# A change to a kernel

A Trainium2 kernel in raw Bass. Each change is traced through the code before it is run; then its result is given, and at the end why.

## The inputs

From the reference program:

~~~python
D_MODEL = 1024
BATCH = 1
SEQ = 1024
DEPTH = 1
CHUNK = 64
Q_BLOCK = 128
EPS = 1e-6
POOL_WIDTH = D_MODEL // 4
POOL_WINDOWS = (2, 4, 8, 16)
POOL_GROUPS = len(POOL_WINDOWS)
POOL_GROUP = POOL_WIDTH // POOL_GROUPS
GLA_WIDTH = D_MODEL // 4
GLA_HEADS = 4
GLA_HEAD_DIM = GLA_WIDTH // GLA_HEADS
GLA_GATE_RANK = 16
GLA_TAU = 16.0
FOX_WIDTH = D_MODEL - POOL_WIDTH - GLA_WIDTH
FOX_HEAD_DIM = 64
FOX_HEADS = FOX_WIDTH // FOX_HEAD_DIM
D_FF = ((-(-8 * D_MODEL // 3)) + 255) // 256 * 256
IN_SIZES = (POOL_WIDTH,
            GLA_WIDTH, GLA_WIDTH, GLA_WIDTH, GLA_WIDTH,
            GLA_GATE_RANK,
            FOX_WIDTH, FOX_WIDTH, FOX_WIDTH,
            FOX_HEADS)
IN_WIDTH = sum(IN_SIZES)
CTX_LEN = 256
GRID_W = 64
N_MIXERS = 3
N_ATTN = (DEPTH + 2) // N_MIXERS
N_FNET = (DEPTH + 1) // N_MIXERS
N_RWKV = DEPTH // N_MIXERS
NORM_EPS = 1e-6
DA_HEADS = 8
DA_HEAD_DIM = D_MODEL // DA_HEADS // 2
ROPE_BASE = 10000.0
SUBLN_EPS = 1e-5
FN_GROUPS = 8
def setup_inputs(seed=0):
    out = dict(first_inputs(seed))
    for name, value in second_inputs(seed + 1).items():
        if name != "x":
            out[name + "_2"] = value
    return out
def setup_inputs(seed=0):
    import zlib
    import numpy as np
    out = dict(_drawn_inputs(seed))
    spreads = {}
    factors = {'ln1': 3.414,
     'b_a': 3.943,
     'gla_gn': 8.0,
     'ln2': 4.226,
     'ln_f': 2.736,
     'ctx_2': 4.021,
     'c_ctx_2': 2.996,
     'norm_gain_2': 8.0,
     'ada_b_2': 3.912,
     'final_gain_2': 7.858,
     'da_lam_q_2': 8.0,
     'da_lam_k_2': 8.0,
     'da_subln_gain_2': 22.206}
    for name, (base, spread) in spreads.items():
        noise = np.random.default_rng([zlib.crc32(name.encode()), seed]).standard_normal(out[name].shape)
        drawn = base * np.exp(spread * noise) if base else spread * noise
        out[name] = jnp.asarray(drawn.astype(out[name].dtype))
    for name, factor in factors.items():
        out[name] = (out[name] * factor).astype(out[name].dtype)
    return out
~~~

## The kernel

This version passes the check below. Parts that the changes do not touch are left out, as marked.

~~~python
import math
from collections import namedtuple
from contextlib import ExitStack
import numpy as np
import concourse.bass as bass
from concourse import mybir
F32 = mybir.dt.float32
F32R = mybir.dt.float32r
U32 = mybir.dt.uint32
ACT = mybir.ActivationFunctionType
ALU = mybir.AluOpType
AX = mybir.AxisListType
P = 128
D = 1024
KT = D // P
SEQ = 1024
# ... lines 17 to 46 left out
def next_place(nc):
    return (nc.sbuf_base + 31) // 32 * 32
# ... lines 49 to 56 left out
        self.wh = self.sb("w_hi", [P, 2, D], F32R)
        at = self.wl_at = nc.sbuf_base
        self.wl = self.sb("w_lo", [P, 2, D], F32R)
        assert nc.sbuf_base - at == 8 * D
        self.wraw = nc.alloc_sbuf_tensor_at("w_whole", [P, 2, D], F32, offset=at)
        self.cols = self.sb("cols_sb", [P, NCOLS], F32)
# ... lines 63 to 68 left out
        self.ps = [self.psum[:, i * 512:(i + 1) * 512] for i in range(8)]
# ... lines 70 to 80 left out
        self.core, self.name, self.stack = core, name, ExitStack()
# ... lines 82 to 90 left out
class Weights:
    def __init__(self, ph, core, bufs, last, pieces, raws=2):
        self.in_place = raws == 0
        self.raw = core.wraw if self.in_place else ph.sb("w_raw", [P, raws, D], F32)
        self.raw_of = [b % max(raws, 1) if raws else b for b in range(2)]
        self.core, self.bufs, self.last, self.pieces = core, bufs, last, pieces
        self.loaded = [ph.sem(f"w_loaded{b}") for b in range(2)]
        self.hi = [ph.sem(f"w_hi{b}") for b in range(2)]
        self.lo = [ph.sem(f"w_lo{b}") for b in range(2)]
        self.piece_done = ph.sem("piece_done")
# ... lines 101 to 104 left out
    def load(self, sync, i, c, src):
# ... lines 106 to 116 left out
        sync.dma_start(self.raw[:, self.raw_of[b], :], src).then_inc(self.loaded[b], 16)
    def wait_free(self, eng, i, c):
        b = self.bufs[c]
        before = [x for x in range(c) if self.bufs[x] == b]
        if before:
            eng.wait_ge(self.piece_done, (i + 1) * self.pieces + self.last[before[-1]] + 1)
        else:
            final = [x for x in range(len(self.bufs)) if self.bufs[x] == b][-1]
            eng.wait_ge(self.piece_done, i * self.pieces + self.last[final] + 1)
    def round_hi(self, act, i, c):
        b = self.bufs[c]
        act.wait_ge(self.loaded[b], self.nth(i, c) * 16 + 16)
        if not self.in_place:
            self.wait_free(act, i, c)
        act.activation(self.core.wh[:, b, :], self.raw[:, self.raw_of[b], :], ACT.Copy).then_inc(self.hi[b], 1)
# ... lines 132 to 134 left out
    def subtract_lo(self, pool, i, c):
        b = self.bufs[c]
        pool.wait_ge(self.hi[b], self.nth(i, c) + 1)
        pool.tensor_tensor(self.core.wl[:, b, :], self.raw[:, self.raw_of[b], :], self.core.wh[:, b, :].bitcast(F32),
                           ALU.subtract).then_inc(self.lo[b], 1)
    def start_pieces(self, pe):
        pe.sem_inc(self.piece_done, self.pieces)
# ... lines 142 to 144 left out
    def contract(self, pe, c, out, hi, lo, at, n, k):
        b = self.bufs[c]
        wh, wl = self.core.wh[:, b, k * P:(k + 1) * P], self.core.wl[:, b, k * P:(k + 1) * P]
        rh, rl = hi[:, k, at:at + n], lo[:, k, at:at + n]
        pe.matmul(out, wh, rh, start=(k == 0), stop=False)
        pe.matmul(out, wh, rl, start=False, stop=False)
        last = pe.matmul(out, wl, rh, start=False, stop=(k == KT - 1))
        if k == KT - 1:
            last.then_inc(self.piece_done, 1)
# ... lines 154 to 192 left out
    def __init__(self, ph, core, y, hi, lo, groups, width, gain, bias=None, first_bank=0, slots=None, tmp=None):
        self.core, self.y, self.hi_t, self.lo_t = core, y, hi, lo
# ... lines 195 to 198 left out
        self.hi = ph.sem("h_hi")
        self.lo = ph.sem("h_lo")
        self.tmp_done = ph.sem("h_tmp") if bias else None
        self.tmp = tmp if tmp is not None else ph.sb("h_tmp", [P, 2, width * P], F32) if bias else None
    def pe(self, pe, g, ks=range(KT)):
# ... lines 204 to 213 left out
    def act(self, act, g, ks=range(KT)):
# ... lines 215 to 220 left out
    def dve(self, dve, g, ks=range(KT)):
# ... lines 222 to 236 left out
class MixerWeights:
    FRONT, FRONT_PIECES, PAIR_PIECES = 9, 18, 6
    SOURCE = (0, 3, 4, 5, 6, 7, 8, 9, 10)
    def __init__(self, ph, core, first_raw):
        self.core = core
        self.loaded = [ph.sem(f"w_loaded{b}") for b in range(2)]
        self.hi = [ph.sem(f"w_hi{b}") for b in range(2)]
        self.lo = [ph.sem(f"w_lo{b}") for b in range(2)]
        self.piece_done = ph.sem("piece_done")
        self.first_raw = first_raw
        self.first_loaded, self.half_hi, self.half_lo = (ph.sem(n) for n in ("w_first_loaded", "w_half_hi", "w_half_lo"))
# ... lines 248 to 257 left out
    def behind(self, j):
        return ((0, 13, self.pool_done(1), 9), (1, 10, self.pool_done(3), 10))[j]
    def done(self, i, p):
        return i * self.PAIR_PIECES + self.FRONT_PIECES + p + 1
    def pool_done(self, m):
        return 4 * self.PAIR_PIECES + self.FRONT_PIECES + m + 1
    def load(self, sync, tile, src):
        b, use, free, _ = tile
        if not (isinstance(free, int) and free == 0):
            sync.wait_ge(self.piece_done, free)
        sync.dma_start(self.core.wraw[:, b, :], src).then_inc(self.loaded[b], 16)
    HALVES = (slice(0, HALF), slice(HALF, D))
# ... lines 270 to 281 stand in the diff
                                              (self.half_lo, self.lo[b])):
            pool.wait_ge(ready, count)
            pool.tensor_tensor(self.core.wl[:, b, cols], self.first_raw[:, cols],
# ... lines 285 to 300 stand in the diff
        w = self.core.wh[:, b, :].rearrange("p (k c) -> p k c", k=KT)
        raw = self.core.wraw[:, b, :].rearrange("p (k c) -> p k c", k=KT)
        return w[:, :, 0:self.GATES], w[:, :, self.GATES:P], raw[:, :, 0:self.GATES]
    def round_gates(self, act, tile):
        b, use = tile[:2]
        hi, _, raw = self.gate_parts(b)
        act.wait_ge(self.loaded[b], use * 16 + 16)
        act.activation(hi, raw, ACT.Copy).then_inc(self.hi[b], 1)
    def subtract_gates(self, pool, tile):
        b, use = tile[:2]
        hi, lo, raw = self.gate_parts(b)
        pool.wait_ge(self.hi[b], use + 1)
        pool.tensor_tensor(lo, raw, hi.bitcast(F32), ALU.subtract).then_inc(self.lo[b], 1)
    def contract_gates(self, pe, tile, out, at, k):
# ... lines 315 to 317 left out
        if k == KT - 1:
            last.then_inc(self.piece_done, 1)
# ... lines 320 to 322 left out
    def contract(self, pe, tile, out, at, k):
        b = tile[0]
        wh, wl = self.core.wh[:, b, k * P:(k + 1) * P], self.core.wl[:, b, k * P:(k + 1) * P]
        rh, rl = self.core.hh[:, k, at:at + HALF], self.core.hl[:, k, at:at + HALF]
        pe.matmul(out, wh, rh, start=(k == 0), stop=False)
        pe.matmul(out, wh, rl, start=False, stop=False)
        last = pe.matmul(out, wl, rh, start=False, stop=(k == KT - 1))
        if k == KT - 1:
            last.then_inc(self.piece_done, 1)
def mixers(core, mix, mix_at, gates):
    nc, d, ps = core.nc, core.d, core.ps
    PAIRS, UNITS = 4, 16
    SLOTS, PIECE_BANK, O_BANK, FIRST_BANKS = 32, 7, 6, (6, 7)
    V_BANKS, FIRST_V_BANKS = (7, 3), (6, 3)
    COUNT = [0, 0, 0, 3, 5, 1, 1, 1, 5, 1, 1, 1, 1, 1, 1, 2, 1, 1, 1, 1, 4, 1, 1, 1, 5, 2, 2, 2, 2, 0, 0, 0]
    FIRST_IN_SLOT = {4: 5, 5: 1, 6: 1, 7: 1, 8: 2}
    assert len(COUNT) == SLOTS and sum(COUNT) == 6 * KT
# ... lines 340 to 352 stand in the diff
    HALVES = 2 * len(RowProjection.PARTLY)
    early_before = lambda t: sum(n for slot, n in EARLY_COUNT.items() if slot < t)
    early_units = {t: [(u // 2, u % 2) for u in range(early_before(t), early_before(t + 1))] for t in EARLY_COUNT}
    early_ends = {t: [a for a, n in us if n == 1] for t, us in early_units.items()}
    assert early_before(SLOTS) == 2 * HALVES and len(EARLY_BANK) == HALVES
    with Phase(core, "fox") as ph, Phase(core, "gla") as pg, Phase(core, "gate") as pa, Phase(core, "in") as pi:
        qk_at = next_place(nc)
        qk = GatedScores(ph)
        next_rows = core.next_rows
        v_at = next_place(nc)
        v = ph.sb("v_hi_lo", [P, 2 * SEQ], F32R)
        v_parts = v[:, :].rearrange("p (t q m) -> p t q m", t=NT, q=4)
# ... lines 365 to 370 stand in the diff
        large_at = next_place(nc)
        pe_l = ph.sb("p_large", [P, 4, SEQ], F32)
        pt_at = next_place(nc)
# ... lines 374 to 388 left out
        over = lambda name, shape, at, dt=F32: nc.alloc_sbuf_tensor_at(name, shape, dt, offset=at)
# ... lines 390 to 406 left out
        part = lambda pr, j: qkvg0[:, j, :] if pr == 0 else (qk1[:, 0, :], qk1[:, 1, :], v1[:, :], g1[:, :])[j]
# ... lines 408 to 423 left out
        ws = MixerWeights(ph, core, mix[:, 0, :])
# ... lines 425 to 427 left out
        s_xp = [ph.sem(f"x_again{t}") for t in range(HALVES // 2)]
        s_early_lo, s_early_mm, s_early_sum, s_early_st = (ph.sem(n) for n in ("early_lo", "early_mm", "early_sum", "early_stored"))
        tr = Transposes(pi, core, y, core.hh, core.hl, 2, 4, lambda k: core.cols[:, C_LN1 + k:C_LN1 + k + 1])
# ... lines 431 to 437 left out
        mean_of = lambda t: [t in ts for ts in MEANS].index(True)
# ... lines 439 to 442 left out
        s_f, s_fact, s_spread = pa.sem("f_step"), pa.sem("f_act"), pa.sem("f_spread")
# ... lines 444 to 449 stand in the diff
        s_om, s_oev, s_sm, s_rs, s_y = (pg.sem(n) for n in ("o_mm", "o_act", "squares_mm", "rstd", "y_step"))
        names = ("parts gates_hi gate_rows k_copied consts_r staged q_hi k_hi q_done k_done v_turned v_hi v_done f_rows "
# ... lines 452 to 462 left out
        half = lambda p: slice((p % 2) * HALF, (p % 2 + 1) * HALF)
# ... lines 464 to 469 left out
        with nc.Block() as block:
            @block.sync
            def _(sync):
# ... lines 473 to 505 left out
                sync.wait_ge(s["v_turned"], 2 * PAIRS)
                sync.wait_ge(ws.hi[1], 10)
                sync.dma_start(second_raw, d["w_o"][RowProjection.EARLY[1], :, :]).then_inc(ws.loaded[1], 16)
                ws.load(sync, ws.behind(0), d["w_o"][RowProjection.EARLY[0], :, :])
                sync.wait_ge(ws.piece_done, ws.pool_done(3))
                for n, t in enumerate(RowProjection.PARTLY):
                    sync.dma_start(x_plus[n], d["x"][t, :, :]).then_inc(s_xp[n], 16)
                sync.wait_ge(s["scored"], PAIRS * UNITS)
                for k in RowProjection.LOADED_BEFORE:
                    sync.dma_start(next_rows[:, k, :], d["w_o"][k, :, :]).then_inc(s["w_o_loaded"], 16)
                for n, t in enumerate(RowProjection.PARTLY):
                    sync.wait_ge(s_early_sum, 2 * n + 2)
                    sync.dma_start(d["x_plus"][t, :, :], x_plus[n]).then_inc(s_early_st, 16)
                sync.wait_ge(s_early_st, 16 * len(RowProjection.PARTLY))
                sync.wait_ge(s["w_o_loaded"], 16 * len(RowProjection.LOADED_BEFORE))
            @block.gpsimd
            def _(pool):
# ... lines 523 to 547 left out
                def body(i, more):
                    for slot in range(SLOTS):
# ... lines 550 to 554 left out
                        if not more and slot == 2:
                            ws.subtract_lo(pool, ws.pool(1))
# ... lines 557 to 567 left out
                            lag_sum(0, slot - 8)
                        if slot == 10:
# ... lines 570 to 576 stand in the diff
                        if slot == 19:
                            lag_sum(1, 0)
# ... lines 579 to 586 left out
                pool.dma_start(core.cols[:, :], d["cols"]).then_inc(s_first, 16)
# ... lines 588 to 609 left out
            def _(act):
# ... lines 611 to 621 left out
                def copy(p):
                    act.wait_ge(ws.piece_done, p + 1)
# ... lines 624 to 634 left out
                def absolute():
                    for n in range(4):
                        act.wait_ge(s_lm, n + 1)
                        act.activation(ab[:, n // 2, half(n)], ps[n][:, :], ACT.Abs,
                                       bias=core.cols[:, C_BA + n // 2:C_BA + n // 2 + 1]).then_inc(s_abs, 1)
# ... lines 640 to 686 left out
                def stage(n, p, bank=PIECE_BANK):
                    act.wait_ge(ws.piece_done, ws.done(n, p))
# ... lines 689 to 719 left out
                def pool_copy(m):
                    act.wait_ge(ws.piece_done, ws.pool_done(m))
                    act.activation(u[:, m // 2, half(m)], ps[PIECE_BANK][:, :], ACT.Copy).then_inc(s_u, 1)
                def pool_scale(m):
                    c = m // 2
                    act.wait_ge(s_pm, m + 1)
                    act.activation(mix[:, c, half(m)], ps[MIX_BANK[m]][:, :], ACT.Copy,
                                   scale=core.cols[:, C_POOL + c:C_POOL + c + 1]).then_inc(s_pscaled, 1)
# ... lines 728 to 736 stand in the diff
                        act.wait_ge(ws.piece_done, ws.pool_done(3))
                        act.activation(core.hh[:, k, tokens], mix[:, k, tokens], ACT.Copy).then_inc(s["feat_hi"], 1)
                def body(i, more):
                    for slot in range(SLOTS):
                        h, j = slot // 16, slot % 16
                        if more and slot in (3, 11):
                            ws.round_hi(act, ws.pair(i + 1, (0, 3, 11).index(slot)))
                        if not more and slot == 2:
                            ws.round_hi(act, ws.pool(1))
                        if not more and slot in POOL_COPY:
                            pool_copy(POOL_COPY.index(slot))
                        if not more and slot in POOL_SCALE:
                            pool_scale(POOL_SCALE.index(slot))
# ... lines 750 to 755 left out
                                piece(i + 1, slot)
                            turned(i, h, 0, 0)
# ... lines 758 to 764 stand in the diff
                        if j != 4:
                            piece(i + 1, slot)
# ... lines 767 to 769 left out
                            k_hi(i + 1, slot - 26)
                        if slot == 30:
# ... lines 772 to 780 stand in the diff
                table_of_roots()
                square(0)
# ... lines 783 to 787 left out
                ws.round_hi(act, ws.front(1))
# ... lines 789 to 835 left out
                ws.round_hi(act, ws.pair(0, 1, first=True))
# ... lines 837 to 841 left out
                ws.round_hi(act, ws.pair(0, 2, first=True))
# ... lines 843 to 846 left out
                k_hi(0, 0)
                k_hi(0, 1)
# ... lines 849 to 858 stand in the diff
                first = Steps(dve, s_step)
                f = Steps(dve, s_f)
# ... lines 861 to 866 left out
                def mean(j):
                    on_act = [t for t in MEANS[j] if t in SQUARES_ACT]
                    if on_act:
                        dve.wait_ge(s_ss, SQUARES_ACT.index(on_act[-1]) + 1)
# ... lines 871 to 953 left out
                def gate_rows(i, h):
                    qk.gates_of_queries(dve, h, gates[:, :], sel[:, 2 * i + h, :]).then_inc(s["f_rows"], 1)
# ... lines 956 to 966 left out
                def early_sums(slot):
                    for a in early_ends.get(slot, ()):
                        dve.wait_ge(s_xp[a // 2], 16)
                        dve.wait_ge(s_early_mm, a + 1)
                        dve.tensor_tensor(x_half(a), ps[EARLY_BANK[a]][:, :], x_half(a), ALU.add).then_inc(s_early_sum, 1)
                def maxes(i, h, qb):
                    dve.wait_ge(s["scored"], i * UNITS + h * 8 + qb + 1)
                    at = score_at(qb)
                    dve.tensor_reduce(nm[:, qb % 2:qb % 2 + 1], core.psum[:, at:at + (qb + 1) * P], AX.X, ALU.max,
                                      negate=True).then_inc(s["maxed"], 1)
                def recip(i, h, qb):
                    dve.wait_ge(s["probs"], i * UNITS + h * 8 + qb + 3)
                    dve.reciprocal(rs[:, qb % 2:qb % 2 + 1], rs[:, qb % 2:qb % 2 + 1]).then_inc(s["recips"], 1)
# ... lines 980 to 985 left out
                def output(i, h, g):
                    dve.wait_ge(s["pv_done"], nth_pt(i, h, g, nkt[g] - 1) + 3)
                    r, rest = slice(h * DH, (h + 1) * DH), slice((1 - h) * DH, (2 - h) * DH)
# ... lines 989 to 992 left out
                def last_output(i):
# ... lines 994 to 999 left out
                    for n in range(2):
                        dve.wait_ge(s["o_rest"], i * 4 + 5 + n)
# ... lines 1002 to 1011 stand in the diff
                            if j:
                                recip(i, h, j - 1)
                        if j == 8:
                            recip(i, h, 7)
# ... lines 1016 to 1034 left out
                            k_lo(i + 1, slot - 26)
                        if slot == 30:
# ... lines 1037 to 1042 stand in the diff
                        last_output(i)
                dve.sem_inc(s["pt_lo"], 2)
# ... lines 1045 to 1116 left out
                    k_lo(0, z)
# ... lines 1118 to 1123 stand in the diff
                pe.sem_inc(s["pt_turned"], 12)
                pe.sem_inc(s["pv_done"], 2)
                def project(a, b):
                    for unit in range(a, b):
# ... lines 1128 to 1130 left out
                        if k == 0:
# ... lines 1132 to 1135 left out
                            elif 3 <= p < ws.FRONT_PIECES + 2:
# ... lines 1137 to 1219 left out
                def contract_pool(m, k):
                    if k == 0:
                        if m == 0:
                            ws.wait_half(pe, PAIRS)
# ... lines 1224 to 1227 left out
                        else:
                            pe.wait_ge(s["v_done"], 2 * PAIRS)
# ... lines 1230 to 1236 left out
                def early_product(a, n):
                    k, t, c = RowProjection.EARLY[n], RowProjection.PARTLY[a // 2], a % 2
                    if a == 0:
                        ws.wait_tile(pe, ws.behind(n))
# ... lines 1241 to 1243 left out
                    elif n == 0:
                        before = [b for b in range(a) if EARLY_BANK[b] == EARLY_BANK[a]]
# ... lines 1246 to 1252 stand in the diff
                    if n == 1:
                        last.then_inc(s_early_mm, 1)
# ... lines 1255 to 1263 left out
                def score(i, h, qb):
                    pe.wait_ge(s["probs"], i * UNITS + h * 8 + qb + (-1 if qb in (2, 3) else 1))
                    if qb == 0:
                        pe.wait_ge(s["pt_lo"], nth_pt(i, h, 0, 0) + 1)
                        pe.wait_ge(s["f_rows"], 2 * i + h + 1)
# ... lines 1269 to 1313 left out
                def body(i, more):
# ... lines 1315 to 1317 left out
                    for slot in range(SLOTS):
# ... lines 1319 to 1321 left out
                        if not more and slot in (17, 19):
                            pe.wait_ge(s_pscaled, (17, 19).index(slot) + 1)
# ... lines 1324 to 1327 left out
                        if not more and slot == 21:
                            pe.wait_ge(s_early_sum, EARLY_BANK.index(5) + 1)
# ... lines 1330 to 1421 left out
class RowProjection:
# ... lines 1423 to 1425 left out
    PARTLY = range(4, NT)
    def __init__(self, ph, core, feat, w_src, raw, wh, wl):
        self.core, self.feat, self.w_src, self.raw, self.wh, self.wl = core, feat, w_src, raw, wh, wl
        self.loaded = [ph.sem(f"row_loaded{k}") for k in range(KT)]
# ... lines 1430 to 1432 left out
    def sync(self, sync):
        for k in self.ORDER:
            if k in self.LOADED_BEFORE:
                sync.sem_inc(self.loaded[k], 16)
            else:
                sync.dma_start(self.raw[:, k, :], self.w_src[k, :, :]).then_inc(self.loaded[k], 16)
    def act(self, act):
        for k in self.ORDER:
            if k in self.LATE:
                act.activation(self.core.hh[:, k, :], self.feat[:, k, :], ACT.Copy).then_inc(self.fhi, 1)
            if k not in self.LOADED_BEFORE:
                act.wait_ge(self.loaded[k], 16)
            act.activation(self.wh[:, k, :], self.raw[:, k, :], ACT.Copy).then_inc(self.whi, 1)
    def row_rest(self, eng, k):
        eng.wait_ge(self.whi, self.ORDER.index(k) + 1)
# ... lines 1448 to 1469 left out
    def wait_row(self, pe, k):
        if k in self.ON_DVE:
            pe.wait_ge(self.wlo_dve, self.ON_DVE.index(k) + 1)
        else:
            pe.wait_ge(self.wlo, self.ON_POOL.index(k) + 1)
    def pe_first(self, pe):
# ... lines 1476 to 1480 left out
        for k in rows:
            self.wait_row(pe, k)
            if k in self.LATE:
                pe.wait_ge(self.flo, self.LATE.index(k) + 1)
# ... lines 1485 to 1498 left out
class ModulatedTurn:
    ON_ACT = (1, 3, 6)
    def __init__(self, ph, core, rows, hi, lo, tmp, gain, bias):
        self.core, self.rows, self.hi_t, self.lo_t, self.tmp, self.gain, self.bias = core, rows, hi, lo, tmp, gain, bias
        self.ready, self.turned, self.hi, self.lo, self.whole_act, self.whole_dve = (
            ph.sem(n) for n in ("t_ready", "t_turned", "t_hi", "t_lo", "t_whole_act", "t_whole_dve"))
# ... lines 1505 to 1525 left out
    def dve(self, dve, g, k):
# ... lines 1527 to 1537 left out
        o = slice(g * HALF, (g + 1) * HALF)
        dve.tensor_tensor(self.lo_t[:, k, o], self.tmp[:, n % 2, :], self.hi_t[:, k, o].bitcast(F32), ALU.subtract)\
           .then_inc(self.lo, 1)
class QuadrantProducts:
    ORDER = ("p1", "p6", "p5", "p7", "p2", "p3", "p4")
    FROM_T = {"p5": 1, "p6": 2, "p7": 3, "p4": 4}
    BANK = {"p1": 0, "p2": 0, "p6": 1, "p7": 2, "p4": 2, "p5": 3, "p3": 3}
    FIRST = ("p1", "p6", "p5", "p7")
# ... lines 1546 to 1552 stand in the diff
        slots = {"p1": (80, 82), "p6": (84, 86), "p5": (88, 90), "p7": (92, 94)}
        hi_at = {q: mix_at + 1024 * a for q, (a, _) in slots.items()}
        lo_at = {q: mix_at + 1024 * b for q, (_, b) in slots.items()}
        for n, q in enumerate(("p2", "p3", "p4")):
# ... lines 1557 to 1559 left out
        self.t_raw = {q: place(f"gu_{q}_whole", [P, HALF], lo_at[q]) for q in ("p5", "p6", "p7")}
        self.t_raw["p4"] = place("gu_p4_whole", [P, HALF], mix_at + 120 * 1024)
        self.silu_first = place("gu_silu_first", [P, HALF], mix_at + 122 * 1024)
        self.raw = place("gu_w_next", [P, 2, D], mix_at + 96 * 1024)
# ... lines 1564 to 1585 left out
    def prepared(self, what):
        return self.PREPARED.index(what) + 1
    def load(self, sync, i):
        if not (isinstance(i, int) and i == 1):
            sync.wait_ge(self.s["lo"], self.nth(i - 1, "p3"))
        for c in range(2):
            sync.dma_start(self.raw[:, c, :], self.core.d["w_gu"][2 * i + c, :, :]).then_inc(self.s["loaded"], 16)
    def store_first(self, sync, i):
        if isinstance(i, int) and i == 0:
            sync.wait_ge(self.s["prepared"], self.prepared("hid1"))
        else:
            sync.wait_ge(self.s["summed"], self.summed(i, "hid1"))
        sync.dma_start(self.hid_dram[i, :, 0:HALF], self.hid[:, 0:HALF]).then_inc(self.s["stored1"], 16)
    def store_second(self, sync, i):
        if isinstance(i, int) and i == 0:
            sync.wait_ge(self.s["prepared"], self.prepared("hid2"))
        else:
            sync.wait_ge(self.s["summed"], self.summed(i, "hid2"))
        sync.dma_start(self.hid_dram[i, :, HALF:SEQ], self.hid[:, HALF:SEQ]).then_inc(self.s["stored2"], 16)
    def sums_of_weights(self, dve, i):
        s = self.s
        dve.wait_ge(s["loaded"], 32 * i)
# ... lines 1608 to 1610 left out
        dve.tensor_tensor(self.t_raw["p7"][:, :], self.b22, self.b12, ALU.subtract).then_inc(s["t"], 1)
# ... lines 1612 to 1615 left out
    def round_w(self, act, i, q):
        if q in self.plain:
            act.wait_ge(self.s["loaded"], 32 * i)
# ... lines 1619 to 1622 left out
        if not (isinstance(i, int) and i == 1):
            act.wait_ge(self.s["done"], self.nth(i - 1, q))
        act.activation(self.w_hi[q][:, :], src, ACT.Copy).then_inc(self.s["hi"], 1)
    def rest_w(self, pool, i, q):
        src = self.plain[q] if q in self.plain else self.t_raw[q][:, :]
        pool.wait_ge(self.s["hi"], self.nth(i, q))
# ... lines 1629 to 1635 stand in the diff
        if q == "p2":
            pe.wait_ge(s["evicted"], self.evicted(i, "p1"))
        if q == "p3":
            pe.wait_ge(s["summed"], self.summed(i, "v"))
        if q == "p4":
            pe.wait_ge(s["summed"], self.summed(i, "c22"))
        if not first:
            if q == "p1":
                pe.wait_ge(s["evicted"], self.evicted(i - 1, "silu1"))
            before = {"p6": "u", "p5": "up1", "p7": "c21"}.get(q)
            if before:
                pe.wait_ge(s["summed"], self.summed(i - 1, before))
        out = self.core.ps[self.BANK[q]][:, :]
# ... lines 1649 to 1656 stand in the diff
        last.then_inc(s["done"], 1)
    def copy_p1(self, act, i):
        act.wait_ge(self.s["done"], self.nth(i, "p1"))
        if not (isinstance(i, int) and i == 1):
            act.wait_ge(self.s["summed"], self.summed(i - 1, "c21"))
        act.activation(self.u[:, :], self.core.ps[0][:, :], ACT.Copy).then_inc(self.s["evicted"], 1)
    def silu_of_first(self, act, i):
        act.wait_ge(self.s["done"], self.nth(i, "p2"))
        if not (isinstance(i, int) and i == 1):
            act.wait_ge(self.s["summed"], self.summed(i - 1, "hid1"))
# ... lines 1667 to 1679 left out
    def add_p7(self, dve, i):
        dve.wait_ge(self.s["summed"], self.summed(i, "v"))
        dve.wait_ge(self.s["done"], self.nth(i, "p7"))
        dve.tensor_tensor(self.v[:, :], self.core.ps[2][:, :], self.v[:, :], ALU.add).then_inc(self.s["summed"], 1)
    def first_half(self, dve, i):
        o = self.hid[:, 0:HALF]
        dve.wait_ge(self.s["stored1"], 16 * i)
        dve.wait_ge(self.s["done"], self.nth(i, "p3"))
# ... lines 1688 to 1701 left out
def second_half(core, ph, pg, pd, mix, mix_at, hid, hid_at):
    nc, d, ps = core.nc, core.d, core.ps
# ... lines 1704 to 1707 left out
    over = lambda name, shape, at, dt=F32: nc.alloc_sbuf_tensor_at(name, shape, dt, offset=at)
# ... lines 1709 to 1726 left out
    raw = over("down_w_raw", [P, 2, D], raw_at)
# ... lines 1728 to 1745 left out
    ws = Weights(pg, core, [0, 1], [1, 3], 4, raws=0)
    hid_dram = nc.dram_tensor("kept_hid", (FT, P, SEQ), F32, kind="Internal").ap()
    qp = QuadrantProducts(pg, core, lambda name, shape, at, dt=F32: over(name, shape, at, dt), mix_at, hid_dram)
    token_rows = lambda t: y[:, t, :].rearrange("p (k n) -> p k n", k=KT)
    whole_of = lambda ts, k: y[:, ts, :].rearrange("p t (k n) -> p t k n", k=KT)[:, :, 4 * k:4 * k + 4, :]
    whole11, whole12, whole21, whole22 = (whole_of(slice(4 * t, 4 * t + 4), k) for t in range(2) for k in range(2))
    by_token_tile = lambda ap: ap.rearrange("p k (t n) -> p t k n", t=4)
    s_whole = pg.sem("h_whole")
    s1, s2, s4 = (by_token_tile(qp.s_raw[q][:, :, :]) for q in ("p5", "p6", "p3"))
    s_cond, s_ada, s_ada_done, s_mods, s_gate_st = (pg.sem(n) for n in ("cond", "ada_loaded", "ada_done", "mods", "gate_stored"))
    S_HI_COND, MODS_DONE, GATE_DONE = 5, 2, 3
    s_cx, s_css, s_cms, s_ct, s_chi, s_clo, s_hc_st, s_hc = (
        pg.sem(f"ctx_{n}") for n in ("loaded", "squares_and_root", "means_and_rows", "turned", "hi", "whole_and_lo", "kept",
# ... lines 1759 to 1763 left out
    loaded = [pd.sem(f"w_loaded{b}") for b in range(2)]
# ... lines 1765 to 1786 left out
    def load_feature(sync, g, n, b):
        sync.dma_start(feat[:, b, :], hid_dram[n, :, g * HALF:(g + 1) * HALF]).then_inc(loaded[b], 16)
    def sync_program(sync):
# ... lines 1790 to 1801 left out
        def tile(i, last=False):
# ... lines 1803 to 1806 left out
            if isinstance(i, int) and i == 1:
                sync.wait_ge(qp.s["prepared"], qp.prepared("s3_lo"))
# ... lines 1809 to 1827 left out
        for b in range(2):
            sync.dma_start(raw[:, b, :], d["w_down"][b, :, :]).then_inc(loaded[b], 16)
        sync.wait_ge(qp.s["lo"], qp.nth(LAST_TILE, "p3"))
# ... lines 1831 to 1836 left out
        for g in range(2):
            def body(i, first, last):
# ... lines 1839 to 1841 left out
                for b in range(2):
                    sync.wait_ge(wlo, g * FT + 2 * i + b + 1)
                    sync.dma_start(raw[:, b, :], d["w_down"][2 * i + b, :, :]).then_inc(loaded[b], 16)
# ... lines 1845 to 1871 left out
    def pool_program(pool):
# ... lines 1873 to 1913 left out
        for g in range(2):
            def body(i, first, last):
                for b in range(2):
                    hi, lo = weights(g, first, last, b)
                    pool.wait_ge(whi, g * FT + 2 * i + b + 1)
                    pool.tensor_tensor(lo, raw[:, b, :], hi.bitcast(F32), ALU.subtract).then_inc(wlo, 1)
# ... lines 1920 to 1926 left out
    def weights(g, first, last, b):
        wh, wl = (last_wh, last_wl) if g and last else (first_wh, first_wl) if first and not g else (core.wh, core.wl)
# ... lines 1929 to 1944 left out
    def act_program(act):
# ... lines 1946 to 1957 left out
        def silu(p):
            act.wait_ge(ws.piece_done, first_done(p))
# ... lines 1960 to 1964 left out
        act.wait_ge(qp.s["prepared"], qp.prepared("s2"))
        round_s("p6", qp.s_raw["p6"][:, :, :])
        act.wait_ge(qp.s["prepared"], qp.prepared("s4"))
# ... lines 1968 to 1971 left out
        act.wait_ge(qp.s["prepared"], qp.prepared("s1"))
        round_s("p5", qp.s_raw["p5"][:, :, :])
        qp.round_w(act, 1, "p7")
        act.wait_ge(ws.piece_done, 8)
        act.activation(by_token_tile(qp.a["p7"][0]), whole11, ACT.Copy).then_inc(qp.s["s_hi"], 1)
# ... lines 1977 to 2021 left out
        def first_hi(act):
            act.wait_ge(s_hc_st, 64)
            act.wait_ge(qp.s["done"], qp.nth(LAST_TILE, "p5"))
            for b in range(2):
                act.wait_ge(loaded[b], 32)
                act.activation(weights(0, True, False, b)[0], raw[:, b, :], ACT.Copy).then_inc(whi, 1)
# ... lines 2028 to 2030 left out
        for g in range(2):
            def body(i, first, last):
                for b in range(2):
# ... lines 2034 to 2036 left out
                    act.wait_ge(loaded[b], (g * (FT // 2) + i) * 32 + 32)
                    if not (g and last):
                        act.wait_ge(mm, n + 1)
                    act.activation(weights(g, first, last, b)[0], raw[:, b, :], ACT.Copy).then_inc(whi, 1)
# ... lines 2041 to 2082 left out
    def dve_program(dve):
# ... lines 2084 to 2112 left out
        def gated(p):
            dve.wait_ge(qp.s["evicted"], p + 1)
            dve.wait_ge(ws.piece_done, first_done(p + 2))
            o = qp.hid[:, p * HALF:(p + 1) * HALF]
            dve.tensor_tensor(o, ps[2 + p][:, :], o, ALU.mult).then_inc(qp.s["prepared"], 1)
# ... lines 2118 to 2121 left out
        def sum_of_tokens(behind, out, a, b, op=ALU.subtract):
            dve.wait_ge(qp.s["prepared"], qp.prepared(behind))
            dve.tensor_tensor(out, a, b, op).then_inc(qp.s["prepared"], 1)
        dve.wait_ge(s_st[NT // 2 - 1], 32)
        dve.wait_ge(tr.lo, KT * NT)
        o = slice((NT - 1) * P, NT * P)
        dve.tensor_tensor(token_rows(NT - 1), core.hh[:, :, o].bitcast(F32), core.hl[:, :, o].bitcast(F32), ALU.add)\
           .then_inc(qp.s["prepared"], 1)
        dve.wait_ge(s_whole, NT + 1)
# ... lines 2131 to 2151 stand in the diff
                qp.gate_of_second(dve, i - 1)
                qp.second_half(dve, i - 1)
                if isinstance(i, int) and i == 2:
# ... lines 2155 to 2161 left out
            if isinstance(i, int) and i in TWICE:
# ... lines 2163 to 2235 left out
    def pe_program(pe):
        ws.start_pieces(pe)
        op.pe_first(pe)
        first, second = range(0, 4), range(4, KT)
# ... lines 2240 to 2268 left out
        def tile(i):
            for q in qp.ORDER:
                if isinstance(i, int) and i == 1:
                    if q == "p1":
                        pe.wait_ge(qp.s["evicted"], 1)
                    if q == "p6":
                        pe.wait_ge(qp.s["evicted"], 2)
                        pe.wait_ge(qp.s["prepared"], qp.prepared("s2_lo"))
# ... lines 2277 to 2287 stand in the diff
        pe.wait_ge(s_cms, CTX_ROWS)
        for k in range(KT):
# ... lines 2290 to 2366 left out
class HeadWeights:
# ... lines 2368 to 2370 left out
    def __init__(self, ph, core):
        self.core = core
        self.loaded = [ph.sem(f"w_loaded{b}") for b in range(2)]
        self.hi = [ph.sem(f"w_hi{b}") for b in range(2)]
        self.lo = [ph.sem(f"w_lo{b}") for b in range(2)]
        self.piece_done = ph.sem("piece_done")
# ... lines 2377 to 2382 left out
    def load(self, sync, h, c, src, before):
        if before is not None:
            sync.wait_ge(self.piece_done, before)
        b = self.BUF[c]
        sync.dma_start(self.core.wraw[:, b, :], src).then_inc(self.loaded[b], 16)
    def round_hi(self, act, h, c):
        b = self.BUF[c]
        act.wait_ge(self.loaded[b], self.nth(h, c) * 16 + 16)
        act.activation(self.core.wh[:, b, :], self.core.wraw[:, b, :], ACT.Copy).then_inc(self.hi[b], 1)
    def subtract_lo(self, pool, h, c):
        b = self.BUF[c]
        pool.wait_ge(self.hi[b], self.nth(h, c) + 1)
        pool.tensor_tensor(self.core.wl[:, b, :], self.core.wraw[:, b, :], self.core.wh[:, b, :].bitcast(F32),
                           ALU.subtract).then_inc(self.lo[b], 1)
# ... lines 2397 to 2399 left out
    def contract(self, pe, c, out, hi, lo, at, n, k, own=None):
        b = self.BUF[c]
        wh, wl = own or (self.core.wh[:, b, :], self.core.wl[:, b, :])
        wh, wl = wh[:, k * P:(k + 1) * P], wl[:, k * P:(k + 1) * P]
        rh, rl = hi[:, k, at:at + n], lo[:, k, at:at + n]
        pe.matmul(out, wh, rh, start=(k == 0), stop=False)
        pe.matmul(out, wh, rl, start=False, stop=False)
        last = pe.matmul(out, wl, rh, start=False, stop=(k == KT - 1))
        if k == KT - 1:
            last.then_inc(self.piece_done, 1)
def differential_attention(core, ph, mix_at, lead):
    nc, d, ps, hc = core.nc, core.d, core.ps, lead.hc
# ... lines 2412 to 2417 left out
    TURN_BANK, O_BANK, SS_BANK, VT_BANK = (7, 6, 5), (0, 3), (4, 7), (4, 2, 6)
# ... lines 2419 to 2435 left out
    if True:
# ... lines 2437 to 2452 left out
        rr = ph.sb("recip", [P, 2, 2], F32)
# ... lines 2454 to 2456 left out
        first_raw = {c: place(f"first_{c}_whole", [P, D], 16 + 8 * m + 4) for m, c in enumerate("kz")}
        ws = HeadWeights(ph, core)
# ... lines 2459 to 2485 left out
        s_first_loaded, s_first_hi, s_first_lo = ({c: ph.sem(f"first_{c}_{n}") for c in "kz"} for n in ("loaded", "hi", "lo"))
# ... lines 2487 to 2513 left out
        with nc.Block() as block:
# ... lines 2515 to 2902 left out
            def _(dve):
# ... lines 2904 to 2934 left out
                def maxes(h, qb, z):
                    dve.wait_ge(s[f"score{z}"], h * 8 + qb + 1)
                    dve.tensor_reduce(nm[:, qb % 2, z:z + 1], core.psum[:, 1536 * z:1536 * z + NKEY], AX.X, ALU.max,
                                      negate=True).then_inc(s[f"max{z}"], 1)
# ... lines 2939 to 3340 left out
        core = Core(nc, ctx, d)
# ... lines 3342 to 3435 left out
~~~

## The check

Each version is built for the chip and then run in the instruction-level simulator with its race detector on. The run must end, and the outputs must be finite and agree with the reference within bounds. A version can fail by a data race, a semaphore race, a deadlock, NaN or inf, wrong values, a read of memory that it has not written, or a refusal by the build. The simulator fills memory that was never written with NaN and refuses most reads of bytes that still belong to an earlier tile. The race detector takes semaphore waits and drains, with what follows from them, as order. Queue order serves between TensorE's matmuls and transposes, except in the row-tile case below; on another engine it does not order a compute instruction's write after an earlier compute instruction's read, whatever the distance. It also counts as data races, when nothing orders them, two engines on one PSUM bank and 32-partition quadrant, reads included; two matmuls from different row tiles of one tiling mode into one bank and quadrant; and two Pool instructions in which different Q7 cores both read or both write the same 16 partitions, the cores being counted from each operand's start partition. A wait on an engine's compute instruction covers its earlier compute instructions. Most reads of SBUF or PSUM bytes last written under another tensor's name are refused, padding included.

## Change 1, to the kernel above

~~~diff
--- before.py
+++ after.py
@@ -270,12 +270,13 @@
     def load_first(self, sync, n, src):
         sync.wait_ge(self.lo[0], 2 * n + 3)
         sync.dma_start(self.first_raw, src).then_inc(self.first_loaded, 16)
-    def round_halves(self, act, n):
+    def round_half(self, act, n, z):
         b, use, free, _ = self.pair(n, 0)
-        act.wait_ge(self.first_loaded, n * 16)
-        act.wait_ge(self.piece_done, free)
-        for cols, signal in zip(self.HALVES, (self.half_hi, self.hi[b])):
-            act.activation(self.core.wh[:, b, cols], self.first_raw[:, cols], ACT.Copy).then_inc(signal, 1)
+        if z == 0:
+            act.wait_ge(self.first_loaded, n * 16)
+            act.wait_ge(self.piece_done, free)
+        cols, signal = self.HALVES[z], (self.half_hi, self.hi[b])[z]
+        act.activation(self.core.wh[:, b, cols], self.first_raw[:, cols], ACT.Copy).then_inc(signal, 1)
     def subtract_halves(self, pool, n):
         b, use = self.pair(n, 0)[:2]
         for cols, ready, count, signal in zip(self.HALVES, (self.half_hi, self.hi[b]), (n, use + 1),
@@ -285,16 +286,14 @@
                                self.core.wh[:, b, cols].bitcast(F32), ALU.subtract).then_inc(signal, 1)
     def wait_half(self, pe, n):
         pe.wait_ge(self.half_lo, n)
-    def round_hi(self, act, tile, raw=None):
+    def round_hi(self, act, tile):
         b, use = tile[:2]
         act.wait_ge(self.loaded[b], tile[3] * 16 + 16)
-        raw = self.core.wraw[:, b, :] if raw is None else raw
-        act.activation(self.core.wh[:, b, :], raw, ACT.Copy).then_inc(self.hi[b], 1)
-    def subtract_lo(self, pool, tile, raw=None):
+        act.activation(self.core.wh[:, b, :], self.core.wraw[:, b, :], ACT.Copy).then_inc(self.hi[b], 1)
+    def subtract_lo(self, pool, tile):
         b, use = tile[:2]
         pool.wait_ge(self.hi[b], use + 1)
-        raw = self.core.wraw[:, b, :] if raw is None else raw
-        pool.tensor_tensor(self.core.wl[:, b, :], raw, self.core.wh[:, b, :].bitcast(F32),
+        pool.tensor_tensor(self.core.wl[:, b, :], self.core.wraw[:, b, :], self.core.wh[:, b, :].bitcast(F32),
                            ALU.subtract).then_inc(self.lo[b], 1)
     GATES = DH
     def gate_parts(self, b):
@@ -340,13 +339,13 @@
     units = [[(u // KT, u % KT) for u in range(sum(COUNT[:t]), sum(COUNT[:t + 1]))] for t in range(SLOTS)]
     ends = {t: p for t in range(SLOTS) for p, k in units[t] if k == KT - 1}
     assert len(ends) == 6
-    POOL_COUNT = {3: 4, 4: 4, 5: 3, 6: 3, 7: 2, 8: 6, 9: 2, 10: 2, 11: 2, 12: 1, 13: 1, 14: 1, 15: 1}
+    POOL_COUNT = {3: 4, 4: 4, 5: 4, 6: 4, 7: 2, 8: 4, 9: 2, 10: 2, 11: 2, 12: 1, 13: 1, 14: 1, 15: 1}
     pool_before = lambda t: sum(n for slot, n in POOL_COUNT.items() if slot < t)
     pool_units = {t: [(u // KT, u % KT) for u in range(pool_before(t), pool_before(t + 1))] for t in POOL_COUNT}
     assert pool_before(SLOTS) == 4 * KT
-    POOL_COPY, POOL_MIX, POOL_SCALE = (5, 8, 10, 15), (13, 15, 30, 31), (14, 16, 31, 32)
+    POOL_COPY, POOL_MIX, POOL_SCALE = (5, 7, 10, 15), (13, 15, 30, 31), (14, 16, 31, 32)
     MIX_BANK, LAST_BANK = (2, 3, 2, 3), 0
-    ROUND_SLOTS, REST_SLOTS, EARLY_HI, EARLY_LO, OTHER_HI = (10, 15), (11, 15), (16, 17), (17, 18), (26, 27)
+    ROUND_SLOTS, REST_SLOTS, EARLY_HI, EARLY_LO, SECOND_HOME, OTHER_HI = (10, 12), (11, 12), (15, 16), (15, 16), (24, 25), (26, 27)
     EARLY_TOKENS, OTHER_TOKENS = slice(HALF, SEQ), slice(0, HALF)
     EARLY_COUNT = {20: 4, 24: 5, 25: 2, 26: 2, 27: 1, 28: 1, 29: 1}
     EARLY_BANK = (7, 5, 7, 1, 7, 1, 7, 1)
@@ -365,6 +364,7 @@
         v_hi_part = lambda j: v_parts[:, 4 * j:4 * j + 4, 0:4:3, :]
         v_lo_part = lambda j: v_parts[:, 4 * j:4 * j + 4, 1:3, :]
         v_of = lambda h, kt: v[:, (2 * kt + h) * P:(2 * kt + h + 1) * P]
+        st_at = next_place(nc)
         st = ph.sb("next_qkv", [P, 3, SEQ], F32)
         small_at = next_place(nc)
         pe_s = ph.sb("p_small", [P, 4, HALF], F32)
@@ -444,6 +444,8 @@
         s_u, s_pool, s_pooled, s_pm, s_pscaled = (
             pa.sem(n) for n in ("u_copied", "pool_step", "pooled", "pool_mm", "pool_scaled"))
         second_raw = st[:, 2, :]
+        second_hi = over("wo_second_hi", [P, D], mix_at + 4 * SEQ * KT, F32R)[:, :]
+        second_lo = over("wo_second_lo", [P, D], st_at + 8 * SEQ, F32R)[:, :]
         s_state0, s_att0, s_dve = pg.sem("state_zeroed"), pg.sem("att_zeroed"), pg.sem("dve_step")
         s_arg, s_exp, s_prod, s_tm, s_tev = (pg.sem(n) for n in ("exp_args", "exps", "products", "turned", "turned_copied"))
         s_am, s_aev, s_kv, s_st = (pg.sem(n) for n in ("att_mm", "att_masked", "kv_mm", "state_step"))
@@ -570,7 +572,12 @@
                             pooled(0)
                         if slot in REST_SLOTS:
                             n = REST_SLOTS.index(slot)
-                            ws.subtract_lo(pool, ws.behind(n), (None, second_raw)[n])
+                            if n == 0:
+                                ws.subtract_lo(pool, ws.behind(0))
+                            else:
+                                pool.wait_ge(ws.hi[1], 11)
+                                pool.tensor_tensor(second_lo, second_raw, second_hi.bitcast(F32),
+                                                   ALU.subtract).then_inc(ws.lo[1], 1)
                         if slot in EARLY_LO:
                             n = EARLY_LO.index(slot)
                             feature_lo(n, n, EARLY_TOKENS)
@@ -728,9 +735,17 @@
                 def early_act(slot):
                     if slot in ROUND_SLOTS:
                         n = ROUND_SLOTS.index(slot)
-                        if n == 1:
-                            act.wait_ge(ws.piece_done, ws.pool_done(3))
-                        ws.round_hi(act, ws.behind(n), (None, second_raw)[n])
+                        if n == 0:
+                            ws.round_hi(act, ws.behind(0))
+                        else:
+                            act.wait_ge(ws.loaded[1], 16 * 11)
+                            act.wait_ge(s["f_rows"], 2 * PAIRS)
+                            act.activation(second_hi, second_raw, ACT.Copy).then_inc(ws.hi[1], 1)
+                    elif slot in SECOND_HOME:
+                        if slot == SECOND_HOME[0]:
+                            act.wait_ge(ws.lo[1], 11)
+                        home, src = ((core.wh, second_hi), (core.wl, second_lo))[SECOND_HOME.index(slot)]
+                        act.activation(home[:, 1, :], src, ACT.Copy)
                     elif slot in EARLY_HI + OTHER_HI:
                         slots, tokens = (EARLY_HI, EARLY_TOKENS) if slot in EARLY_HI else (OTHER_HI, OTHER_TOKENS)
                         k = RowProjection.EARLY[slots.index(slot)]
@@ -758,7 +773,7 @@
                         if j >= 8:
                             for kt in second_turns[j]:
                                 turned(i, h, 1, kt)
-                        if not more and slot in ROUND_SLOTS + EARLY_HI + OTHER_HI:
+                        if not more and slot in ROUND_SLOTS + EARLY_HI + SECOND_HOME + OTHER_HI:
                             early_act(slot)
                         if not more:
                             continue
@@ -772,9 +787,10 @@
                             act.wait_ge(s["pv_done"], nth_pt(i, 1, 1, 3) + 3)
                             v_hi(i + 1, 0, V_BANKS[0])
                     if more:
-                        ws.round_halves(act, i + 2)
+                        ws.round_half(act, i + 2, 0)
                         act.wait_ge(s["pv_done"], nth_pt(i, 1, 1, 7) + 3)
                         v_hi(i + 1, 1, V_BANKS[1])
+                        ws.round_half(act, i + 2, 1)
                     else:
                         pool_scale(POOL_SCALE.index(SLOTS))
                 act.sem_inc(s["probs"], 2)
@@ -849,10 +865,11 @@
                 rstd(1)
                 stage(0, 4, FIRST_BANKS[0])
                 stage(0, 5, FIRST_BANKS[1])
-                ws.round_halves(act, 1)
                 v_hi(0, 0, FIRST_V_BANKS[0])
                 act.wait_ge(s["f_rows"], 1)
                 v_hi(0, 1, FIRST_V_BANKS[1])
+                for z in range(2):
+                    ws.round_half(act, 1, z)
                 pairs(act, body)
             @block.vector
             def _(dve):
@@ -1002,10 +1019,15 @@
                         if n == 0:
                             dve.wait_ge(s["pv_done"], nth_pt(i, 1, 1, 7) + 3)
                         dve.tensor_tensor(out, last[n * DH:(n + 1) * DH, :], out, ALU.add).then_inc(s["o_rest"], 1)
+                def first_maxes(i):
+                    for j in range(4):
+                        maxes(i, 0, j)
+                        if j:
+                            recip(i, 0, j - 1)
                 def body(i, more):
-                    for slot in range(SLOTS):
+                    for slot in range(4, SLOTS):
                         h, j = slot // 16, slot % 16
-                        if slot == 16:
+                        if slot == 20:
                             output(i, 0, 1)
                         if j < 8:
                             maxes(i, h, j)
@@ -1037,6 +1059,7 @@
                             v_lo(i + 1, 0, V_BANKS[0])
                     if more:
                         v_lo(i + 1, 1, V_BANKS[1])
+                        first_maxes(i + 1)
                     if more:
                         output(i, 1, 1)
                     else:
@@ -1118,6 +1141,7 @@
                 gated(1)
                 for j in range(2):
                     v_lo(0, j, FIRST_V_BANKS[j])
+                first_maxes(0)
                 pairs(dve, body)
             @block.tensor
             def _(pe):
@@ -1246,7 +1270,8 @@
                         if before:
                             pe.wait_ge(s_early_sum, before[-1] + 1)
                     f, w = slice(t * P, (t + 1) * P), slice(c * HALF, (c + 1) * HALF)
-                    out, wh, wl = ps[EARLY_BANK[a]][:, :], core.wh[:, n, w], core.wl[:, n, w]
+                    out = ps[EARLY_BANK[a]][:, :]
+                    wh, wl = (second_hi[:, w], second_lo[:, w]) if n else (core.wh[:, 0, w], core.wl[:, 0, w])
                     pe.matmul(out, core.hh[:, k, f], wh, start=(n == 0), stop=False)
                     pe.matmul(out, core.hh[:, k, f], wl, start=False, stop=False)
                     last = pe.matmul(out, core.hl[:, k, f], wh, start=False, stop=(n == 1))
@@ -1546,7 +1571,7 @@
     PARTS = 4
     SUMMED = ("u", "v", "c22", "up1", "hid1", "c21", "hid2")
     EVICTED = ("p1", "silu1", "silu2")
-    PREPARED = ("h7", "s3", "s2", "s4", "s2_lo", "s1", "hid1", "hid2", "s1_lo", "s3_lo_first", "s3_lo", "s4_lo")
+    PREPARED = ("h7", "s3", "s2", "s4", "s2_lo", "s1", "hid1", "s4_lo", "hid2", "s1_lo", "s3_lo")
     def __init__(self, ph, core, place, mix_at, hid_dram):
         self.core, self.hid_dram = core, hid_dram
         at = core.wh_at
@@ -1629,7 +1654,7 @@
         if q not in self.plain:
             pool.wait_ge(self.s["t"], 4 * i)
         pool.tensor_tensor(self.w_lo[q][:, :], src, self.w_hi[q][:, :].bitcast(F32), ALU.subtract).then_inc(self.s["lo"], 1)
-    def product(self, pe, i, q, second=None):
+    def product(self, pe, i, q):
         s = self.s
         pe.wait_ge(s["lo"], self.nth(i, q))
         first = isinstance(i, int) and i == 1
@@ -1649,8 +1674,6 @@
         (ah, al), wh, wl = self.a[q], self.w_hi[q], self.w_lo[q]
         for k in range(self.PARTS):
             o = slice(k * P, (k + 1) * P)
-            if second is not None and k == self.PARTS // 2:
-                pe.wait_ge(s["prepared"], second)
             for m, (w, a) in enumerate(((wh, ah), (wh, al), (wl, ah))):
                 last = pe.matmul(out, w[:, o], a[:, k, :], start=(q in self.FIRST and k == 0 and m == 0),
                                  stop=(k == self.PARTS - 1 and m == 2), skip_group_check=(q not in self.FIRST))
@@ -2131,21 +2154,19 @@
         sum_of_tokens("h7", whole11[:, 2:4], whole11[:, 2:4], whole21[:, 2:4])
         sum_of_tokens("s3", s2, whole22, whole11)
         sum_of_tokens("s2", s4, whole12, s2)
-        def rest_s(q, src, n, ks=slice(0, 4)):
+        def rest_s(q, src, n):
             dve.wait_ge(qp.s["s_hi"], n)
-            lo, hi = (by_token_tile(ap)[:, :, ks] for ap in (qp.a[q][1], qp.a[q][0].bitcast(F32)))
-            dve.tensor_tensor(lo, src[:, :, ks], hi, ALU.subtract)\
+            dve.tensor_tensor(by_token_tile(qp.a[q][1]), src, by_token_tile(qp.a[q][0].bitcast(F32)), ALU.subtract)\
                .then_inc(qp.s["prepared"], 1)
         qp.sums_of_weights(dve, 1)
         dve.wait_ge(qp.s["prepared"], qp.prepared("s4"))
         rest_s("p6", s2, 1)
         sum_of_tokens("h7", s1, whole21, whole22, ALU.add)
         gated(0)
+        rest_s("p3", s4, 2)
         gated(1)
         rest_s("p5", s1, 3)
-        rest_s("p7", whole11, 4, slice(0, 2))
-        rest_s("p7", whole11, 4, slice(2, 4))
-        rest_s("p3", s4, 2)
+        rest_s("p7", whole11, 4)
         def tile(i, between=nothing):
             first, last = (isinstance(i, int) and i == n for n in (1, LAST_TILE))
             if not first:
@@ -2277,11 +2298,10 @@
                     if q == "p5":
                         pe.wait_ge(qp.s["prepared"], qp.prepared("s1_lo"))
                     if q == "p7":
-                        pe.wait_ge(qp.s["prepared"], qp.prepared("s3_lo_first"))
+                        pe.wait_ge(qp.s["prepared"], qp.prepared("s3_lo"))
                     if q == "p3":
                         pe.wait_ge(qp.s["prepared"], qp.prepared("s4_lo"))
-                rows_behind = isinstance(i, int) and i == 1 and q == "p7"
-                qp.product(pe, i, q, qp.prepared("s3_lo") if rows_behind else None)
+                qp.product(pe, i, q)
         tile(1)
         with pe.Fori(2, CTX_AT) as i:
             tile(i)
~~~

### Trace

1. The diff in order.
 - `round_halves` becomes `round_half(act, n, z)`; the waits stay with z=0. It touches `core.wh[:, 0, :]`, `half_hi` and `hi[0]`.
 - `round_hi` and `subtract_lo` lose `raw`.
 - `POOL_COUNT`, `POOL_COPY`, `ROUND_SLOTS`, `REST_SLOTS`, `EARLY_HI` and `EARLY_LO` move; `SECOND_HOME` is new.
 - `st_at`, `second_hi` (`mix_at + 32768`) and `second_lo` (`st_at + 8192`) are new.
 - Pool and ACT handle the second w_o row through them. ACT copies it home at slots 24 and 25.
 - The ACT tail and start reorder halves and `v_hi`.
 - DVE gets `first_maxes`, `range(4, SLOTS)`, and `output(i, 0, 1)` at slot 20.
 - `early_product` reads the new tensors for n=1.
 - `PREPARED` goes from 12 to 11 entries, and the `rest_s` calls move.
 - PE waits once for `s3_lo`.

2. Half rounding. The first call is n=1, after both `v_hi(0, ·)`; the loop calls `i + 2`, giving 2, 3, 4 for i = 0, 1, 2. Each n increments `half_hi` once and `hi[0]` once, as before. Pool waits `half_hi` for n and `hi[b]` for use+1. Could the interposed `pv_done` wait and `v_hi(i + 1, 1, ...)` need the delayed half? That `pv_done` counts products of pair i, while `wait_half` on PE belongs to the next projection, whose first units are at slot 3. No cycle shows. z=1 relies on z=0's wait on the same in-order queue, and that wait came first.

3. Pool projection. The sum is 4+4+4+4+2+4+2+2+2+1+1+1+1 = 32 = 4·8, so the assert holds. Running totals: 8 after slot 4, 16 after slot 6, 24 after slot 9, 32 after slot 15. Pieces end at 4, 6, 9 and 15; copies run at 5, 7, 10 and 15. Piece 2 starts at slot 7, where bank 7 needs copy 1, and that copy waits only for `pool_done(1)`, reached at slot 6. The same relation held for piece 1 at slot 5. It closes.

4. Counts of the second row. `behind(1)` is `(1, 10, pool_done(3), 10)`. The old load wait was 10·16+16 = 176, and the new text waits `16 * 11` = 176. `hi[1]` and `lo[1]` reach 11, the old use+1. `early_product` at a=0 still calls `wait_tile(pe, ws.behind(n))`; its body is left out, but its tile and count are unchanged.

5. Storage of `second_lo`. `st` is `[P, 3, SEQ]` F32, 4096 bytes per part, so `st_at + 8192` is exactly `st[:, 2, :]`, which is `second_raw`. Does Pool then read bytes under a wrong name? It reads `second_raw`, which the DMA wrote under `st`, and writes the same element offsets as `second_lo`, one for one. No element is read after its own overwrite. ACT's read of `second_raw` precedes it through `hi[1] >= 11`. PE and the copy read `second_lo` under its new name. The overlap is deliberate and sound.

6. Storage of `second_hi`. `mix_at + 4*SEQ*KT` is 32768 bytes past the start of `mix`. The added `act.wait_ge(s["f_rows"], 2 * PAIRS)` indicates the `gates` tile: `gate_rows` is the printed reader and increments `f_rows` for each of 8 (pair, half) cases. Waiting for 8 orders all of those reads before the write. The allocation is left out. Can ACT at slot 12 wait for ever? `score(3, 1, 0)` needs `f_rows` 8 as well, so DVE must supply it before the second half. The call's slot is left out. ACT's turns for slot 12 come before `early_act`, so DVE is fed that far.

7. Home copies. At slot 24 ACT waits `lo[1] >= 11`. That covers Pool's subtraction, which itself waited for ACT's `hi[1]`, so the same-engine read of `second_hi` is ordered by semaphore. `core.wh[:, 1, :]` and `core.wl[:, 1, :]` were last read by PE for the pool pieces; ACT's `pool_copy(3)` at slot 15 waited `pool_done(3)`. Pool's earlier writes of `wl` are covered by `lo[1]`. The early products now read `second_hi` and `second_lo`, so the copies race with no PE read. The copies increment nothing, but later ACT work at slots 26 and 27 increments `feat_hi`. The input is F32R on ScalarE without a bitcast; the Trainium skill does not say that this is illegal, and repeated rounding leaves the value alone.

8. Features at slots 15 and 16. In slot 15 `pool_copy(3)` is issued before `early_act`, and the feature copy waits `pool_done(3)` itself, so `core.hh` is free. Could `mix` for `EARLY` still be unfinished? `EARLY` is left out. Row 0 has `pool_scale(1)` at slot 16 and row 1 ends at 32, so a pool row would be a poor choice for an early row. Pool's `feature_lo` follows the same slots.

9. DVE order. Maxima 0 to 3 of each pair now precede `output(i, 1, 1)` of the pair before. They need scores 0 to 3 and probabilities 0 to 2 of the new pair. The printed waits of `score` are on `probs`, `pt_lo` and `f_rows`; none comes from `output`. `v_lo(i + 1, 1)` still stands in front. `output(i, 1, 1)` needs only `pv_done` of pair i, which ACT already required for `v_hi`. The initial case has `first_maxes(0)` after `v_lo(0, 1)`. `recip` for 3 runs in slot 4, so the sequence of maxima and reciprocals is unchanged.

10. Skipped slots 0 to 3 and slot 20. The printed actions at those slots are only maxima and reciprocals; lines 1016 to 1034 are left out. `COUNT` has its first units at slot 3 and its first piece end at slot 4, which fits no DVE work earlier. `output(i, 0, 1)` at slot 20 sits before max 4 of the second head, and the maxima before it need no second-head PV product. No printed wait closes a cycle.

11. `prepared` numbering. DVE increments: h7, s3, s2, s4 give 1 to 4; p6 rest 5; s1 6; hid1 7; p3 rest 8; hid2 9; p5 rest 10; p7 rest 11. The new tuple puts `s4_lo` at 8, `hid2` at 9, `s1_lo` at 10 and `s3_lo` at 11. All match, and all printed waits use names. `rest_s("p3", s4, 2)` waits for s_hi 2, and ACT reaches that after `s4`, before its `s1` wait; s1 is already issued on DVE.

12. Earlier p3 rest. Formerly it followed p7's wait for s_hi 4, which implied `piece_done` 8. Does its low buffer overlie something the first pieces, `s1` or `whole11` still need? The placement is left out. p3's high part was already rounded before that point, so an s4 home separate from the freed quadrant is consistent. No printed overlap appears. For p7, the merged subtraction and the single PE wait at 11 cover all four k.

13. Weighing. No printed line yields a fault. The riskiest new access is ACT's write of `second_hi` over the bytes past `mix`, closed by `act.wait_ge(s["f_rows"], 2 * PAIRS)`. Remaining doubt lies in the hidden placement of p3's low part and the hidden DVE slots. The forecast is that the version passes.

Verdict before the run: it passes the check (chance of passing: 69 in 100).

### Result

The version passed the check. It also gave the right result on a Trainium2 chip.

## Why change 1 passed

A near version failed with a semaphore race:

~~~text
SemaphoreRace: SP (I-212) waits for semaphore $117 fox_early_stored >= 64, which can be met part-way through SP (I-204) (incremented it to 17), SP (I-206) (incremented it to 33), SP (I-208) (incremented it to 49), SP (I-210) (incremented it to 65): on hardware the wait may pass before all of it has landed.
~~~

From that version to this one (the hunks that bear on the fault; 4 others are left out):

~~~diff
--- before.py
+++ after.py
@@ -578,7 +578,5 @@
                                 pool.wait_ge(ws.hi[1], 11)
                                 pool.tensor_tensor(second_lo, second_raw, second_hi.bitcast(F32),
-                                                   ALU.subtract).then_inc(s_early_st, 1)
-                                pool.wait_ge(s_early_st, 1)
-                                pool.tensor_copy(core.wl[:, 1, :], second_lo).then_inc(ws.lo[1], 1)
+                                                   ALU.subtract).then_inc(ws.lo[1], 1)
                         if slot in EARLY_LO:
                             n = EARLY_LO.index(slot)
@@ -742,6 +740,11 @@
                         else:
                             act.wait_ge(ws.loaded[1], 16 * 11)
-                            act.wait_ge(ws.piece_done, ws.pool_done(3))
+                            act.wait_ge(s["f_rows"], 2 * PAIRS)
                             act.activation(second_hi, second_raw, ACT.Copy).then_inc(ws.hi[1], 1)
+                    elif slot in SECOND_HOME:
+                        if slot == SECOND_HOME[0]:
+                            act.wait_ge(ws.lo[1], 11)
+                        home, src = ((core.wh, second_hi), (core.wl, second_lo))[SECOND_HOME.index(slot)]
+                        act.activation(home[:, 1, :], src, ACT.Copy)
                     elif slot in EARLY_HI + OTHER_HI:
                         slots, tokens = (EARLY_HI, EARLY_TOKENS) if slot in EARLY_HI else (OTHER_HI, OTHER_TOKENS)
~~~

The second w_o row is where this could most easily have broken. It is now rounded and split outside `core.wh` and `core.wl`, then carried home. Pool's subtraction ends in `.then_inc(ws.lo[1], 1)`. Before the home copies ACT runs `act.wait_ge(ws.lo[1], 11)`, so `second_lo` is complete when it is copied. ACT's own `act.wait_ge(s["f_rows"], 2 * PAIRS)` holds the write of `second_hi` until `f_rows` stands at 8.

The near version made the subtraction and the home copy of the low part on Pool and ordered them with a borrowed semaphore: the subtraction did `.then_inc(s_early_st, 1)`. The four `x_plus` stores increment that same semaphore by 16 each, and near its end SP runs `sync.wait_ge(s_early_st, 16 * len(RowProjection.PARTLY))`, which is 64. With the extra 1 the count runs 17, 33, 49, 65, as the message lists, so 64 can be met while one increment of the stores is still missing. The message gives the rule. The Trainium skill's DMA page agrees: only the full count means that all the data has landed. Here only the stores increment `s_early_st`, as far as the printed lines show, so 64 is exactly four full stores.

The trace in hindsight. The forecast was right. Step 7 decided it, with `lo[1] >= 11` ordering the home copies after Pool's subtraction. The trace never looked at `s_early_st`, where the near version broke; in the passing version no hunk of change 1 touches it. Steps 6, 8, 9, 10 and 12 rested partly on left-out lines: the tile behind `mix`, the rows in `EARLY`, the DVE slots, and the place of p3's low part. The pass settles these doubts for the simulator and its race detector, and the chip's right result agrees. The F32R input of ACT's home copy, left open in step 7, was also accepted by the build.

To carry over. When a compute instruction borrows a semaphore that DMAs also increment, recount the final wait: the added 1, unless it is ordered after that wait or after the DMAs' increments, lets a wait for 16 per DMA pass before every DMA has fully landed.
